# A change to a kernel

A Trainium2 kernel in Tile for eight cores. Each change is traced through the code before it is run; then its result is given, and at the end why.

## The inputs

From the reference program:

~~~python
D_MODEL = 1024
BATCH = 1
SEQ = 256
DEPTH = 2
GRID_W = 64
CTX_LEN = 256
EPS = 1e-6
N_MOD = 9
D_FF = 2816
CONV_A_W = 256
CONV_A_K = 3
SGU_W = 256
SGU_GROUPS = 4
SGU_GROUP_W = SGU_W // SGU_GROUPS
CHUNK = 128
DA_HEADS = 4
DA_HEAD_DIM = 64
DA_W = DA_HEADS * 2 * DA_HEAD_DIM
ROPE_BASE = 10000.0
ROPE_NF = DA_HEAD_DIM // 4
Q_BLOCK = 128
CONF_W = 256
CONF_K = 31
N_BRANCH = 4
A_OFF = 0
B_OFF = A_OFF + 3 * CONV_A_W
Q_OFF = B_OFF + 2 * SGU_W
K_OFF = Q_OFF + DA_W
V_OFF = K_OFF + DA_W
D_OFF = V_OFF + DA_W
G_OFF = D_OFF + 2 * CONF_W
IN_COLS = G_OFF + N_BRANCH * D_MODEL
kernel_name = "hybrid_gated_mixers_dit_block"
_drawn_inputs = setup_float32
def setup_float32(seed: int = 0) -> dict:
    key = jax.random.key(0)
    ks = iter(jax.random.split(key, 32))
    def nrm(shape, scale):
        return scale * jax.random.normal(next(ks), shape, jnp.float32)
    L, D = DEPTH, D_MODEL
    return {
        "x": nrm((BATCH, SEQ, D), 1.0),
        "c": nrm((BATCH, D), 1.0),
        "ctx": nrm((BATCH, CTX_LEN, D), 1.0),
        "c_ctx": nrm((D,), 1.0),
        "w_ada": nrm((L, D, N_MOD * D), 0.5 * D ** -0.5),
        "b_ada": nrm((L, N_MOD * D), 0.02),
        "norm_g": 1.0 + nrm((L, 3, D), 0.02),
        "ffn1_w1": nrm((L, D, D_FF), D ** -0.5),
        "ffn1_w3": nrm((L, D, D_FF), D ** -0.5),
        "ffn1_w2": nrm((L, D_FF, D), D_FF ** -0.5),
        "ffn2_w1": nrm((L, D, D_FF), D ** -0.5),
        "ffn2_w3": nrm((L, D, D_FF), D ** -0.5),
        "ffn2_w2": nrm((L, D_FF, D), D_FF ** -0.5),
        "w_in": nrm((L, D, IN_COLS), D ** -0.5),
        "conv_a_w": nrm((L, CONV_A_K, CONV_A_W), CONV_A_K ** -0.5),
        "w_a_out": nrm((L, CONV_A_W, D), CONV_A_W ** -0.5),
        "sgu_w": nrm((L, SGU_GROUPS, CHUNK, CHUNK), CHUNK ** -0.5),
        "sgu_b": nrm((L, SGU_GROUPS, CHUNK), 0.02),
        "w_b_out": nrm((L, SGU_W, D), SGU_W ** -0.5),
        "lam_p": nrm((L, 4, DA_HEAD_DIM), 0.1),
        "subln_g": 1.0 + nrm((L, 2 * DA_HEAD_DIM), 0.02),
        "w_c_out": nrm((L, DA_W, D), DA_W ** -0.5),
        "conf_dw": nrm((L, CONF_K, CONF_W), CONF_K ** -0.5),
        "conf_db": nrm((L, CONF_W), 0.02),
        "conf_ln_g": 1.0 + nrm((L, CONF_W), 0.02),
        "conf_ln_b": nrm((L, CONF_W), 0.02),
        "w_d_out": nrm((L, CONF_W, D), CONF_W ** -0.5),
        "w_o": nrm((L, D, D), D ** -0.5),
        "final_g": 1.0 + nrm((D,), 0.02),
    }
def setup_float32(seed=0):
    import zlib
    import numpy as np
    out = dict(_drawn_inputs(seed))
    spreads = {}
    factors = {'norm_g': 4.042,
     'sgu_b': 41.232,
     'lam_p': 8.0,
     'subln_g': 64.0,
     'conf_db': 55.934,
     'conf_ln_g': 64.0,
     'conf_ln_b': 64.0,
     'final_g': 7.633}
    for name, (base, spread) in spreads.items():
        noise = np.random.default_rng([zlib.crc32(name.encode()), seed]).standard_normal(out[name].shape)
        drawn = base * np.exp(spread * noise) if base else spread * noise
        out[name] = jnp.asarray(drawn.astype(out[name].dtype))
    for name, factor in factors.items():
        out[name] = (out[name] * factor).astype(out[name].dtype)
    return out
def setup_inputs():
    return {k: jnp.asarray(v).astype(jnp.bfloat16) for k, v in setup_float32(0).items()}
~~~

## The kernel

This version passes the check below. Parts that the changes do not touch are left out, as marked.

~~~python
import math
import ml_dtypes
import numpy as np
import concourse.bass as bass
from concourse import mybir
from concourse.kernels.custom_comms.mesh import tile_mesh_einops_device
F32 = mybir.dt.float32
I32 = mybir.dt.int32
BF = mybir.dt.bfloat16
HF = mybir.dt.float16
ACT = mybir.ActivationFunctionType
OP = mybir.AluOpType
# ... lines 13 to 16 left out
D_FF_LOC = 352
MT = [(0, 128), (128, 128), (256, 96)]
# ... lines 19 to 34 left out
def _tables():
    d = np.arange(128)
    axis, half, f = (d % 64) // 32, (d % 32) // 16, d % 16
    inv = (10000.0 ** (-np.arange(16, dtype=np.float64) / 16)).astype(np.float32)
    t = np.arange(256)
    pos = np.stack([t // 64, t % 64]).astype(np.float32)
    ang = pos[axis] * inv[f][:, None]
    cs = np.concatenate([np.cos(ang), np.sin(ang)], axis=1).astype(np.float32)
    rot = np.zeros((128, 128), np.float32)
    for i in range(128):
        if half[i] == 0:
            rot[i + 16, i] = -1.0
        else:
            rot[i - 16, i] = 1.0
    mats = np.concatenate([np.eye(128, dtype=np.float32), rot], axis=1).astype(ml_dtypes.bfloat16)
    return cs, mats
def kernel(tc, ins, outs):
    nc = tc.nc
    V, S, T = nc.vector, nc.scalar, nc.tensor
    pid = nc.partition_id()
    hi, j01 = pid // 2, pid % 2
    from contextlib import ExitStack
    SYNC = mybir.DependencyInfo(mybir.DependencyClass.Sync, mybir.DependencyReason.DATA)
    with ExitStack() as es:
        cp = es.enter_context(tc.sbuf_pool(name="const", bufs=1))
        wp = es.enter_context(tc.sbuf_pool(name="wts", bufs=1))
        ap = es.enter_context(tc.sbuf_pool(name="act", bufs=1))
        pp = es.enter_context(tc.psum_pool(name="ps", bufs=8))
        def bank(dt=F32, n=512, tag="mm", bufs=5):
            return pp.tile([128, n], dt, name=tag, tag=tag, bufs=bufs)
        def small(dt=F32, n=512):
            return bank(dt, n, tag="sm", bufs=3)
        W = {}
        loadq = []
        def want(us, key, out, in_):
            loadq.append((us, key, out, in_))
        def issue(after=None):
            us, _, out, in_ = loadq.pop(0)
            ld = nc.sync.dma_start(out=out, in_=in_)
            if after is not None:
                tc.add_manual_dep(ld.ins, after.ins.name, SYNC, reason="load after an exchange")
            return us
        def need(key):
            while any(e[1] == key for e in loadq):
                issue()
        def release(us, after=None):
            while loadq and us >= 0.5 * loadq[0][0]:
                us -= issue(after)
        cs_np, mats_np = _tables()
        cs_d = nc.inline_tensor(cs_np, name="rope_cs")
        mats_d = nc.inline_tensor(mats_np, name="id_rot")
        cin = cp.tile([128, 2], BF, name="cin")
        xin = ap.tile([64, 1024], BF, name="xin", tag="w4", bufs=1)
        mats = cp.tile([128, 256], BF, name="mats")
        ident, rotm = mats[:, 0:128], mats[:, 128:256]
        stage = ap.tile([56, 128], BF, name="stage", tag="o")
        stageb = ap.tile([72, 2, 128], BF, name="stageb", tag="osq")
        stage3 = ap.tile([124, 128], BF, name="stage3", tag="o1")
        nc.scalar.dma_start(out=cin[:, 0:1], in_=ins["c"][:, :].rearrange("o p -> p o"))
        nc.scalar.dma_start(out=cin[:, 1:2], in_=ins["c_ctx"][:].unsqueeze(1))
        nc.scalar.dma_start(out=xin[32:64, :], in_=ins["ctx"][0, :, :])
        nc.scalar.dma_start(out=xin[0:32, :], in_=ins["x"][0, :, :])
        nc.gpsimd.dma_start(out=mats[:], in_=mats_d[:])
        nc.gpsimd.dma_start(out=stage[0:48, :], in_=ins["norm_g"].rearrange("l i (k c) -> (l i k) c", c=128))
        nc.gpsimd.dma_start(out=stageb[:], in_=ins["b_ada"].rearrange("l (i c) -> i l c", c=128))
        nc.gpsimd.dma_start(out=stage3[:], in_=ins["conf_dw"].rearrange("l k (t c) -> (l k t) c", c=128))
        nc.gpsimd.dma_start(out=stage[48:56, :], in_=ins["final_g"].rearrange("(k c) -> k c", c=128))
        ada_w = {}
        def want_ada(l, i):
            rest = list(loadq)
            del loadq[:]
# ... lines 106 to 109 left out
            loadq.extend(rest)
        def want_ffn(l, n):
            w1 = wp.tile([128, 8, D_FF_LOC], BF, name="w1", tag="w1", bufs=2)
            w3 = wp.tile([128, 8, D_FF_LOC], BF, name="w3", tag="w3", bufs=2)
            w2 = wp.tile([128, 3, 1024], BF, name="w2", tag="w2", bufs=2)
            for w, m in ((w1, "_w1"), (w3, "_w3")):
# ... lines 116 to 120 left out
            W[n, l] = (w1, w3, w2)
        def want_mix(l):
# ... lines 123 to 149 left out
            W["mix", l] = (wc, wd, wb, wa, wg, wbo, wo)
        stage2 = cp.tile([20, 128], BF, name="stage2")
        lamb = cp.tile([128, 2, 4, 64], BF, name="lamb")
        wsn = cp.tile([128, 2, 2, 128], BF, name="wsn")
        sgb = cp.tile([1, 2, 2, 128], BF, name="sgb")
        ones_r = cp.tile([1, 64], BF, name="ones_r")
        V.memset(ones_r[:], 1.0)
        csT = cp.tile([128, 2, 256], F32, name="csT")
# ... lines 158 to 160 left out
        def want_vectors():
# ... lines 162 to 164 left out
            want(0.1, "vec", sgb[:], ins["sgu_b"][:, bass.ds(j01 * 2, 2), :].unsqueeze(0))
# ... lines 166 to 168 left out
        want_ffn(0, "ffn1")
        want_ada(0, 0)
        release(4.5)
        ones_d = cp.tile([128, 128], BF, name="ones_d")
        V.memset(ones_d[:], 1.0 / 1024)
        ones_c = cp.tile([128, 128], BF, name="ones_c")
        V.memset(ones_c[:], 1.0 / 256)
        epsr = cp.tile([1, 192], F32, name="epsr")
        V.memset(epsr[:, 0:128], EPS)
        V.memset(epsr[:, 128:192], 1.0)
        identh = cp.tile([128, 128], HF, name="identh")
        V.tensor_copy(out=identh[:], in_=ident)
        sc0 = cp.tile([128, 2], F32, name="sc0")
        S.activation(out=sc0[:], in_=cin[:], func=ACT.Tanh, scale=0.5)
        V.scalar_tensor_tensor(out=sc0[:], in0=sc0[:], scalar=1.0, in1=cin[:], op0=OP.add, op1=OP.mult)
        sc = cp.tile([128, 2], HF, name="sc")
        V.tensor_scalar(out=sc[:], in0=sc0[:], scalar1=0.5, scalar2=None, op0=OP.mult)
        xr = []
        es.enter_context(tc.manual_schedule(engines={mybir.EngineType.PE}))
        for s in range(2):
            xr.append(cp.tile([128, 8, 32], F32, name=f"xr{s}"))
        def load_residual():
            tp = small(BF, 1024)
            for k in range(8):
                T.transpose(out=tp[:, 64 * k : 64 * k + 64], in_=xin[:, 128 * k : 128 * k + 128], identity=ident[0:64, 0:64])
            tpv = tp[:, 0:512].rearrange("p (k s t) -> p s k t", k=8, s=2)
            V.tensor_copy(out=xr[1][:], in_=tpv[:, 1])
            S.copy(out=xr[0][:], in_=tpv[:, 0])
        vecT = cp.tile([128, 56], F32, name="vecT")
        vecB = cp.tile([128, 2, 72], F32, name="vecB")
        dwT = cp.tile([128, 124], F32, name="dwT")
        def load_vectors():
            tp = small(BF, 1024)
            for l in range(2):
                T.transpose(out=tp[:, 72 * l : 72 * l + 72], in_=stageb[:, l, :], identity=ident[0:72, 0:72])
            V.tensor_scalar(out=vecB[:].rearrange("p l i -> p (l i)"), in0=tp[:, 0:144], scalar1=1.0, scalar2=None, op0=OP.mult)
            tp = small(BF, 1024)
            T.transpose(out=tp[:, 0:56], in_=stage[:], identity=ident[0:56, 0:56])
            T.transpose(out=tp[:, 128:252], in_=stage3[:], identity=ident[0:124, 0:124])
            V.tensor_copy(out=vecT[:], in_=tp[:, 0:56])
            V.tensor_scalar(out=dwT[:], in0=tp[:, 128:252], scalar1=0.5, scalar2=None, op0=OP.mult)
        def g_of(i):
            return vecT[:, 8 * i : 8 * i + 8]
        def rsqrt(v, shape, tag, hook=None):
            y = ap.tile(shape, F32, name="rs_y", tag=tag + "y")
            z = ap.tile(shape, F32, name="rs_z", tag=tag + "z")
            t = ap.tile(shape, F32, name="rs_t", tag=tag + "t")
            u = ap.tile(shape, F32, name="rs_u", tag=tag + "u")
            V.tensor_scalar(out=y[:].bitcast(I32), in0=v.bitcast(I32), scalar1=-0.5, scalar2=float(0x5F300000), op0=OP.mult, op1=OP.add)
            V.tensor_tensor(out=t[:], in0=v, in1=y[:], op=OP.mult)
            V.tensor_scalar(out=z[:], in0=y[:], scalar1=RS_C, scalar2=None, op0=OP.mult)
            V.tensor_tensor(out=u[:], in0=t[:], in1=y[:], op=OP.mult)
            if hook:
                hook()
            V.scalar_tensor_tensor(out=t[:], in0=u[:], scalar=RS_A, in1=u[:], op0=OP.add, op1=OP.mult)
            V.scalar_tensor_tensor(out=z[:], in0=t[:], scalar=RS_B, in1=z[:], op0=OP.add, op1=OP.mult)
            return z
        def add_eps(ps, n):
            T.matmul(out=ps[:, 0:n], lhsT=epsr[0:1, 0:128], rhs=epsr[0:1, 128 : 128 + n], start=True, stop=False)
        def allgather(dst, src, stream):
            tile_mesh_einops_device(tc, dst, src, repeat="R p f -> S p R f", replica_groups=GROUPS, stream=stream)
        def alltoall(dst, src, stream):
            tile_mesh_einops_device(tc, dst, src, rearrange="R p S f -> S p R f", replica_groups=GROUPS, stream=stream)
        mods, nrm, gate = {}, {}, {}
        MV = [cp.tile([128, 72, 2], F32, name=f"mods{l}") for l in range(2)]
        for l in range(2):
            for j in range(9):
                mods[l, j] = MV[l][:, 8 * j : 8 * j + 8, :]
        def ada(l, g):
            n, js = 3, range(3 * g, 3 * g + 3)
            ps = small()
            for a, j in enumerate(js):
                need(("ada", l, j))
                for k in range(8):
                    c = 16 * a + 2 * k
                    x_ = T.matmul(out=ps[:, c : c + 2], lhsT=ada_w[l, j][:, 128 * k : 128 * k + 128], rhs=sc[:], start=True, stop=True)
# ... lines 245 to 247 left out
            allgather(mg[:], m[:].rearrange("p a s -> p (a s)"), "m")
# ... lines 249 to 251 left out
        def ada_fin():
            l, g, mg = pend_mod[0]
            c = slice(24 * g, 24 * g + 24)
            V.tensor_reduce(out=MV[l][:, c, :].rearrange("p a s -> p (a s)"), in_=mg[:].rearrange("p r f -> p f r"), axis=AX.X, op=OP.add)
            V.tensor_tensor(out=MV[l][:, c, :], in0=MV[l][:, c, :], in1=vecB[:, l, c].unsqueeze(2).broadcast_to([128, 24, 2]), op=OP.add)
            mod_scales(l, g)
            mod_gates(l, g)
        def mod_scales(l, i):
            a = cp.tile([128, 8, 2], F32, name=f"na{l}{i}")
            V.scalar_tensor_tensor(
                out=a[:], in0=mods[l, 3 * i + 1], scalar=1.0, in1=g_of(3 * l + i).unsqueeze(2).broadcast_to([128, 8, 2]),
                op0=OP.add, op1=OP.mult,
            )
            nrm[l, i] = a
        def mod_gates(l, i):
            g = cp.tile([128, 8, 2], F32, name=f"gt{l}{i}")
            V.tensor_scalar(out=g[:], in0=mods[l, 3 * i + 2], scalar1=(0.5 if i == 1 else 0.25), scalar2=None, op0=OP.mult)
            gate[l, i] = g
        def bt(a, s):
            return a[:, :, s : s + 1].broadcast_to([128, 8, 32])
        def bk(r):
            return r.unsqueeze(1).broadcast_to([128, 8, 32])
        SN = ("x", "c")
        st_ps, st_sq, st_xa = {}, {}, {}
        def square(s):
            sq = ap.tile([128, 8, 32], BF, name="sq", tag=f"sq{s}")
            S.activation(out=sq[:], in_=xr[s][:], func=ACT.Square)
            st_sq[s] = sq
        def mean_sq(s):
            ps = small()
            add_eps(ps, 32)
            for k in range(8):
                T.matmul(out=ps[:, 0:32], lhsT=ones_d[:], rhs=st_sq[s][:, k, :], start=False, stop=(k == 7))
            return rsqrt(ps[:, 0:32], [128, 32], f"rn{s}")
        def scaled(s, a):
            xa = ap.tile([128, 8, 32], F32, name="xa", tag=f"xa{s}")
            V.tensor_tensor(out=xa[:], in0=xr[s][:], in1=a, op=OP.mult)
            st_xa[s] = xa
        HB = {}
        def gather(l, i, s, h):
            if i == 1:
                dst = HB["m", l][:, BASE[s] : BASE[s] + 8, :]
            else:
                hb = ap.tile([128, 8, 256], HF, name="hb", tag=f"hp{s}")
                HB[l, i, s] = hb
                dst = hb[:]
            allgather(dst, h[:].rearrange("p k t -> p (k t)"), SN[s])
        def norm_out(l, i, s):
            return h_out(l, i, s, mean_sq(s)[:])
        def h_out(l, i, s, r):
            xa = st_xa[s]
            V.tensor_tensor(out=xa[:], in0=xa[:], in1=bk(r), op=OP.mult)
            h = ap.tile([128, 8, 32], HF, name="h", tag=f"h{s}")
            x_ = V.tensor_tensor(out=h[:], in0=xa[:], in1=bt(mods[l, 3 * i], s), op=OP.add)
            gather(l, i, s, h)
            return x_
        RB = {}
        def project_rs(l, i, s, klist, act=False, hook=None):
            part = ap.tile([128, 8, 8, 32], HF, name="part", tag=f"hp{s}")
            first = None
            for ft in range(8):
                ps = bank()
                if hook and ft == 3:
                    hook()
                for n, (lhs, rhs) in enumerate(klist):
                    mm = T.matmul(out=ps[:, 0:256], lhsT=lhs(ft), rhs=rhs, start=(n == 0), stop=(n == len(klist) - 1))
                    first = first or mm
                src = ps[:, 0:256].rearrange("p (c t) -> p c t", c=8)
                g = gate[l, i][:, ft, s : s + 1]
                if act or (ft < 7 if len(klist) > 1 else ft % 2 == 0):
                    S.activation(out=part[:, :, ft, :], in_=src, func=ACT.Copy, scale=g)
                else:
                    V.tensor_scalar(out=part[:, :, ft, :], in0=src, scalar1=g, scalar2=None, op0=OP.mult)
            rb = ap.tile([128, 8, 256], HF, name="rb", tag=f"rb{s}", bufs=1)
# ... lines 326 to 332 stand in the diff
            for r in range(8):
# ... lines 334 to 342 stand in the diff
            w1, w3, _ = W["ffn1" if i == 0 else "ffn2", l]
            need(("ffn1" if i == 0 else "ffn2", l))
            hb = HB[l, i, s]
            if m == 0:
                HID[s] = ap.tile([128, 3, 256], HF, name="hid", tag=f"hid{s}")
            hid = HID[s]
            o, n = MT[m]
            first = None
            t = ap.tile([128, 256], F32, name="ff_t", tag="ff_t", bufs=2)
            for a, w in enumerate((w1, w3)):
                ps = bank()
                for k in range(8):
                    mm = T.matmul(
                        out=ps[0:n, 0:256], lhsT=w[:, k, o : o + n],
# ... lines 357 to 363 stand in the diff
                            diag_part(ndiag[0] - 1, 5 if ndiag[0] == 1 else 6)
                    V.scalar_tensor_tensor(out=t[0:n, :], in0=t[0:n, :], scalar=1.0, in1=ps[0:n, 0:256], op0=OP.add, op1=OP.mult)
                    if hook:
                        hook()
                else:
                    V.tensor_tensor(out=hid[0:n, m, :], in0=t[0:n, :], in1=ps[0:n, 0:256], op=OP.mult)
            return first
        def down(l, i, s, hook=None):
            need(("w2", "ffn1" if i == 0 else "ffn2", l))
            w2 = W["ffn1" if i == 0 else "ffn2", l][2]
            hid = HID[s]
            return project_rs(l, i, s, [
                ((lambda ft, m=m, n=n: w2[0:n, m, 128 * ft : 128 * ft + 128]), hid[0:n, m, :])
                for m, (o, n) in enumerate(MT)
            ], hook=hook)
        lam_init = [0.8 - 0.6 * math.exp(-0.3 * l) for l in range(2)]
        lam = cp.tile([128, 2], F32, name="lam")
        subg = cp.tile([128, 2], F32, name="subg")
        lnh = cp.tile([128, 8], F32, name="lnh")
        wsT = cp.tile([128, 4, 128], BF, name="wsT")
        vecU = cp.tile([128, 20], F32, name="vecU")
        def late_setup_b():
            need("vec")
            tp = small(BF, 1024)
            T.transpose(out=tp[:, 0:20], in_=stage2[:], identity=ident[0:20, 0:20])
            V.tensor_copy(out=vecU[:], in_=tp[:, 0:20])
            V.tensor_scalar(out=lnh[:], in0=vecU[:, 4:12], scalar1=0.5, scalar2=None, op0=OP.mult)
            lprod = cp.tile([128, 4, 64], F32, name="lprod")
            lv = lamb[:].rearrange("p l (a b) d -> p (l a) b d", b=2)
            V.tensor_tensor(out=lprod[:], in0=lv[:, :, 0, :], in1=lv[:, :, 1, :], op=OP.mult)
            lsum = cp.tile([128, 4], F32, name="lsum")
            V.tensor_reduce(out=lsum[:], in_=lprod[:], axis=AX.X, op=OP.add)
            S.activation(out=lsum[:], in_=lsum[:], func=ACT.Exp)
            for l in range(2):
                V.scalar_tensor_tensor(
                    out=lam[:, l : l + 1], in0=lsum[:, 2 * l : 2 * l + 1], scalar=lam_init[l],
                    in1=lsum[:, 2 * l + 1 : 2 * l + 2], op0=OP.add, op1=OP.subtract,
                )
                V.tensor_scalar(out=subg[:, l : l + 1], in0=vecU[:, 12 + l : 13 + l], scalar1=1.0 - lam_init[l], scalar2=None, op0=OP.mult)
            tp = small(BF, 1024)
            for i in range(4):
                T.transpose(out=tp[:, 128 * i : 128 * i + 128], in_=wsn[:, i // 2, i % 2, :], identity=ident)
            V.tensor_copy(out=wsT[:].rearrange("p a b -> p (a b)"), in_=tp[:, 0:512])
        o_eps = cp.tile([128, 129], F32, name="o_eps")
        V.memset(o_eps[:, 128:129], math.sqrt(128 * EPS))
        DG = {}
        dgA = cp.tile([128, 2, 3, 128], BF, name="dgA")
        def diag_a():
            for l in range(2):
                for k in range(3):
                    c = 14 + 3 * l + k
                    S.activation(out=dgA[:, l, k, :], in_=ident, func=ACT.Copy, scale=vecU[:, c : c + 1])
        def diag_part(l, n):
# ... lines 417 to 420 left out
            for i in range(lo, hi_):
                t, k = i // 31, i % 31
                c = l * 62 + k * 2 + t
                S.activation(out=dg[:, t, k, :], in_=ident, func=ACT.Copy, scale=dwT[:, c : c + 1])
        def diag_dve(l, n):
            dg, lo = DG[l]
            DG[l][1] = hi_ = min(62, lo + n)
            for i in range(lo, hi_):
                t, k = i // 31, i % 31
                c = l * 62 + k * 2 + t
                V.tensor_scalar(out=dg[:, t, k, :], in0=ident, scalar1=dwT[:, c : c + 1], scalar2=None, op0=OP.mult)
        BASE = (1, 10)
        def mixer(l):
            last = l == 1
            wc, wd, wb, wa, wg, wbo, wo = W["mix", l]
            hM = HB["m", l]
# ... lines 437 to 442 left out
            qk = ap.tile([128, 2, 2, 256], HF, name="qk", tag="qk", bufs=1)
            vall = ap.tile([128, 4, 128], HF, name="vall", tag="vall", bufs=1)
            q_my = ap.tile([128, 2, 128], HF, name="q_my", tag="q_my", bufs=1)
            send1 = ap.tile([128, 384], HF, name="send1", tag="send1", bufs=1)
            send2 = ap.tile([128, 128], HF, name="send2", tag="send2", bufs=1)
            sendd = ap.tile([128, 128], HF, name="sendd", tag="sendd", bufs=1)
            tgt = ap.tile([128, 2, 4, 256], HF, name="tg", tag="tg", bufs=1)
            ST = {}
            def qk_(s):
                need(("wc", l))
                first = None
                pss = {}
                raw = None if s else ap.tile([128, 2, 256], HF, name="qkraw", tag="qkraw", bufs=1)
                t1 = None if s else ap.tile([128, 2, 256], F32, name="rp1", tag="rp1", bufs=1)
                for a in ((1,) if (last and s) else (1, 0)):
                    ps = bank()
                    for k in range(8):
                        mm = T.matmul(out=ps[:, 0:256], lhsT=wc[:, k, a, :], rhs=hs(s, k), start=(k == 0), stop=(k == 7))
                        first = first or mm
                    if s and a:
                        S.copy(out=qk[:, 1, 1, :], in_=ps[:, 0:256])
                    elif s:
                        V.tensor_scalar(out=q_my[:, 1, :], in0=ps[:, bass.ds(j01 * 128, 128)], scalar1=-0.125, scalar2=None, op0=OP.mult)
                    else:
                        S.copy(out=raw[:, a], in_=ps[:, 0:256])
                        nc.gpsimd.tensor_tensor(out=t1[:, a], in0=raw[:, a], in1=csT[:, 0, :], op=OP.mult)
                ST["raw"], ST["t1"] = raw, t1
                return first
            def vv(s):
                pv = bank()
                for k in range(8):
                    T.matmul(out=pv[:, 0:256], lhsT=wc[:, k, 2, :], rhs=hs(s, k), start=(k == 0), stop=(k == 7))
                vT = ap.tile([128, 256], HF, name="vT", tag="vT")
                x_ = S.copy(out=vT[:], in_=pv[:, 0:256])
                ST["vT", s] = vT
                return x_
            def rope():
                pr = bank()
                T.matmul(out=pr[:], lhsT=rotm, rhs=ST["raw"][:].rearrange("p a t -> p (a t)"), start=True, stop=True)
                t2 = ap.tile([128, 2, 256], F32, name="rp2", tag="rp2", bufs=1)
                V.tensor_tensor(out=t2[:], in0=pr[:].rearrange("p (a t) -> p a t", a=2), in1=csT[:, 1:2, :].broadcast_to([128, 2, 256]), op=OP.mult)
                V.tensor_tensor(out=qk[:, :, 0, :], in0=ST["t1"][:], in1=t2[:], op=OP.add)
                V.tensor_scalar(out=q_my[:, 0, :], in0=qk[:, 0, 0, bass.ds(j01 * 128, 128)], scalar1=-0.125, scalar2=None, op0=OP.mult)
            def vtr(s):
                vT = ST["vT", s]
                pt = small(HF, 1024)
                for c in range(2):
                    x_ = T.transpose(out=pt[:, 128 * c : 128 * c + 128], in_=vT[:, 128 * c : 128 * c + 128], identity=identh[:])
                S.copy(out=vall[:, 2 * s : 2 * s + 2, :].rearrange("p a b -> p (a b)"), in_=pt[:, 0:256])
                return x_
            def scores(s):
# ... lines 494 to 497 left out
                for m in range(2):
                    ps = bank()
                    r = slice(64 * m, 64 * m + 64)
                    rhs = qk[r, 1, 1, :] if s else qk[r, 1, :, :]
                    T.matmul(out=ps[:, 0:keys], lhsT=q_my[r, s, :], rhs=rhs, start=True, stop=True)
                    pss.append(ps)
                for m in range(2):
                    V.tensor_reduce(out=mx[:, m : m + 1], in_=pss[m][:, 0:keys], axis=AX.X, op=OP.min)
                    p = ap.tile([128, 512], BF, name="prob", tag=f"prob{m}")
                    S.activation(
                        out=p[:, 0:keys], in_=pss[m][:, 0:keys], func=ACT.Exp, scale=-1.0,
                        bias=mx[:, m : m + 1], accum_out=ls[:, m : m + 1],
# ... lines 510 to 512 left out
            def attn_t(s):
                nk = 2 if s else 4
                aT = []
                for m in range(2):
                    a = ST["P", s][m]
                    pt = bank(BF, 1024)
                    for k in range(nk):
                        T.transpose(out=pt[:, 128 * k : 128 * k + 128], in_=a[:, 128 * k : 128 * k + 128], identity=ident)
                    t = ap.tile([128, 512], BF, name="aT", tag=f"aT{m}")
                    (V.tensor_copy if m == 0 else S.copy)(out=t[:, 0 : 128 * nk], in_=pt[:, 0 : 128 * nk])
# ... lines 523 to 528 left out
            def pv(s):
                first = None
# ... lines 531 to 533 left out
                for m in (1, 0):
                    p = small()
                    for k in range(nk):
                        x_ = T.matmul(out=p[:, 0:128], lhsT=aT[m][:, 128 * k : 128 * k + 128], rhs=vall[:, 2 * s + k, :], start=(k == 0), stop=(k == nk - 1))
                        first = first or x_
                    po.append(p)
                o1 = ap.tile([128, 128], F32, name="o1", tag="o1")
                S.activation(out=o1[:], in_=po[0][:, 0:128], func=ACT.Copy, scale=rl[:, 1:2])
# ... lines 542 to 545 left out
                S.activation(out=junk[:], in_=o[:], func=ACT.Square, scale=128.0**-0.5, accum_out=ss[:])
                r = rsqrt(ss[:], [128, 1], f"ro{s}")
                on = ap.tile([128, 128], HF, name="on", tag="on")
                V.tensor_scalar(out=on[:], in0=o[:, 0:128], scalar1=r[:], scalar2=None, op0=OP.mult)
                ST["on", s] = on
                return first
            def otr(s):
                pt = small(HF, 1024)
                T.transpose(out=pt[:, 0:128], in_=ST["on", s][:], identity=identh[:])
                V.tensor_scalar(out=send1[:, 256:384] if s else send2[:], in0=pt[:, 0:128], scalar1=subg[:, l : l + 1], scalar2=None, op0=OP.mult)
# ... lines 556 to 594 left out
            def d_var():
# ... lines 596 to 602 left out
                th = ap.tile([128, 2, 64], F32, name="d_th", tag="d_th")
# ... lines 604 to 611 left out
            def b_up():
# ... lines 613 to 619 left out
                a = ap.tile([128, 384], F32, name="ge_a", tag="ge_a", bufs=1)
# ... lines 621 to 629 left out
                V.tensor_scalar(out=mv[:, 1:2], in0=mv[:, 1:2], scalar1=4 * EPS, scalar2=None, op0=OP.add)
                r = rsqrt(mv[:, 1:2], [128, 1], "rb")
                vn = ap.tile([128, 128], HF, name="b_vn", tag="b_vn", bufs=1)
                V.tensor_scalar(out=vn[:], in0=uv[:, bass.ds(j01 * 128, 128)], scalar1=mv[:, 0:1], scalar2=r[:], op0=OP.subtract, op1=OP.mult)
                ST["uv"], ST["vn"] = uv, vn
            def b_gate():
                uv, vn = ST["uv"], ST["vn"]
                ps = small()
                for g in range(2):
                    o = ps[64 * g : 64 * g + 64, 0:128]
                    T.matmul(out=o, lhsT=ones_r[:], rhs=sgb[:, l, g, :], start=True, stop=False)
                    T.matmul(out=o, lhsT=vn[:, 64 * g : 64 * g + 64], rhs=wsT[:, 2 * l + g, :], start=False, stop=True)
                V.scalar_tensor_tensor(out=send1[:, 128:256], in0=ps[:, 0:128], scalar=0.5, in1=uv[:, 256:384], op0=OP.mult, op1=OP.mult)
            def a_all():
                need(("wa", l))
                w6f = ST["w6"]
                ps = bank()
                for i, c0, n, lo in ((1, 0, 130, 31), (2, 130, 130, 31), (0, 260, 128, 32)):
                    for k in range(8):
                        T.matmul(out=ps[:, c0 : c0 + n], lhsT=wa[:, k, i, :], rhs=w6f[:, k, lo : lo + n], start=(k == 0), stop=(k == 7))
                cg = ap.tile([128, 130], F32, name="a_c", tag="a_c", bufs=1)
                S.copy(out=cg[:], in_=ps[:, 0:130])
                u = ap.tile([128, 130], HF, name="a_u", tag="a_u", bufs=1)
                V.tensor_tensor(out=u[:], in0=cg[:], in1=ps[:, 130:260], op=OP.mult)
                bg = ap.tile([128, 128], F32, name="a_b", tag="a_b", bufs=1)
                S.copy(out=bg[:], in_=ps[:, 260:388])
                ST["u"], ST["bg"] = u, bg
            def a_conv():
                ps = small()
                for k in range(3):
                    T.matmul(out=ps[:, 0:128], lhsT=dgA[:, l, k, :], rhs=ST["u"][:, k : k + 128], start=(k == 0), stop=(k == 2))
                V.tensor_tensor(out=send1[:, 0:128], in0=ST["bg"][:], in1=ps[:, 0:128], op=OP.mult)
            def gates(s, i2):
                need(("wg", l))
                ps = bank()
                first = None
                for u2 in range(2):
                    i = 2 * i2 + u2
                    for k in range(8):
                        mm = T.matmul(out=ps[:, 256 * u2 : 256 * u2 + 256], lhsT=wg[:, k, i, :], rhs=hs(s, k), start=(k == 0), stop=(k == 7))
                        first = first or mm
                S.activation(out=tgt[:, s, 2 * i2 : 2 * i2 + 2, :].rearrange("p a t -> p (a t)"), in_=ps[:], func=ACT.Tanh, scale=0.5)
                return first
            def branch_ag1():
                n = 256 if last else 384
                br = ap.tile([128, 8, n], HF, name="br1", tag="br1", bufs=1)
                allgather(br[:], send1[:, 0:n], "m")
                ST["br1"] = br
            def branch_agd():
                br = ap.tile([128, 8, 128], HF, name="brd", tag="brd", bufs=1)
                allgather(br[:], sendd[:], "c")
                ST["brd"] = br
            def branch_ag2():
                br = ap.tile([128, 8, 128], HF, name="br2", tag="br2", bufs=1)
                allgather(br[:], send2[:], "m2")
                ST["br2"] = br
            def sums(ps, c, kl):
                first = None
                for n, (lhs, rhs) in enumerate(kl):
                    x_ = T.matmul(out=ps[:, c : c + 256], lhsT=lhs, rhs=rhs, start=(n == 0), stop=(n == len(kl) - 1))
                    first = first or x_
                return first
            def merge_ab(s):
                need(("wbo", l))
# ... lines 694 to 700 left out
                m = ap.tile([128, 512], HF, name="mrg", tag="mrg")
                V.scalar_tensor_tensor(
                    out=m[:], in0=tgt[:, s, 0:2, :].rearrange("p a t -> p (a t)"), scalar=1.0, in1=ps[:], op0=OP.add, op1=OP.mult,
                )
                mg = ap.tile([128, 256], HF, name="mgd", tag=f"mgd{s}", bufs=1)
                V.tensor_tensor(out=mg[:], in0=m[:, 0:256], in1=m[:, 256:512], op=OP.add)
                ST["mg", s] = mg
                return x_
            def merge_one(s, i, kl):
                ps = small()
                x_ = sums(ps, 0, kl)
                m = ap.tile([128, 256], HF, name="mr1", tag="mr1")
                V.scalar_tensor_tensor(out=m[:], in0=tgt[:, s, i, :], scalar=1.0, in1=ps[:, 0:256], op0=OP.add, op1=OP.mult)
                mg = ST["mg", s]
                V.tensor_tensor(out=mg[:], in0=mg[:], in1=m[:], op=OP.add)
                return x_
            def merge_d(s):
                return merge_one(s, 3, [(wbo[:, 8 + t, :], ST["brd"][:, 4 * s : 4 * s + 4, 64 * t : 64 * t + 64]) for t in range(2)])
            def merge_c(s):
# ... lines 720 to 723 left out
            def proj(s, act=False):
                need(("wo", l))
                mg = ST["mg", s]
                return project_rs(l, 1, s, [((lambda ft: wo[:, 128 * ft : 128 * ft + 128]), mg[:])], act)
            fn = dict(qk=qk_, vv=vv, rope=rope, vtr=vtr, scores=scores, attn_t=attn_t, pv=pv, otr=otr, windows=windows, d_up=d_up,
                      d_conv=d_conv, d_mean=d_mean, d_var=d_var, b_up=b_up, b_gate=b_gate, a_all=a_all, gates=gates,
                      branch_ag1=branch_ag1, branch_agd=branch_agd, branch_ag2=branch_ag2, a_conv=a_conv,
                      merge_ab=merge_ab, merge_c=merge_c, merge_d=merge_d, proj=proj)
            return fn
        hM_ = ap.tile([128, 19, 256], HF, name="hM", tag="hM", bufs=1)
        for p in (0, 9, 18):
            nc.gpsimd.memset(hM_[:, p, :], 0.0)
        HB["m", 0] = HB["m", 1] = hM_
        X, C = 0, 1
        a = ada(0, 0)
        release(2.1, a)
        load_residual()
        for s in (C, X):
            square(s)
        load_vectors()
        ps = small()
        for s in (C, X):
            add_eps(ps[:, 32 * s : 32 * s + 32], 32)
            for k in range(8):
                T.matmul(out=ps[:, 32 * s : 32 * s + 32], lhsT=ones_d[:], rhs=st_sq[s][:, k, :], start=False, stop=(k == 7))
        with tc.manual_schedule(engines={mybir.EngineType.DVE}):
            ada_fin()
            scaled(C, bt(nrm[0, 0], C))
            r2 = rsqrt(ps[:, 0:64], [128, 64], "r2", lambda: scaled(X, bt(nrm[0, 0], X)))
            for s in (C, X):
                h_out(0, 0, s, r2[:, 32 * s : 32 * s + 32])
        diag_part(0, 20)
        wu = small()
        for _ in range(9):
            T.matmul(out=wu[:], lhsT=ident, rhs=W["ffn1", 0][0][:, 0:4, 0:128], start=True, stop=True)
        want_vectors()
        want_mix(0)
        want_ffn(0, "ffn2")
        ndiag[0] = 1
        u = up(0, 0, C, 0)
        release(2.1, u)
        want_ada(0, 1)
        up(0, 0, C, 1)
        release(8.9, u)
        up(0, 0, C, 2)
        ada(0, 1)
        down(0, 0, C)
# ... lines 771 to 774 left out
        up(0, 0, X, 1, lambda: release(5.8, reduce_upd(0, 0, C, (0, 1))))
        up(0, 0, X, 2, lambda: norm_out(0, 1, C))
# ... lines 777 to 779 left out
        u = m["qk"](C)
        release(4.8, u)
        reduce_upd(0, 0, X, (0, 1))
        m["scores"](C)
        d = norm_out(0, 1, X)
        with tc.issue_after(d.ins):
            diag_dve(0, 62)
        m["vv"](C)
        m["attn_t"](C)
        m["vtr"](C)
        m["gates"](C, 0)
        m["windows"]()
        u = m["pv"](C)
# ... lines 793 to 799 stand in the diff
        m["otr"](C)
        m["a_all"]()
        m["scores"](X)
        m["vv"](X)
        m["d_conv"](0)
        m["vtr"](X)
        m["d_conv"](1)
        m["a_conv"]()
        m["d_mean"]()
        m["attn_t"](X)
# ... lines 810 to 841 stand in the diff
                up(l, i, b, 0)
            u = up(l, i, a, 0)
            release(3.5 if pre else 5, u)
            if pre:
                d = pre[0]()
                release(3, d)
            up(l, i, a, 1)
            mid(0)
            up(l, i, a, 2, pre[1] if pre else None)
            down(l, i, a)
            mid(1)
            if early:
                u = up(l, i, b, 1)
                release(3.5, u)
                up(l, i, b, 2, lambda: release(4, reduce_upd(l, i, a, nxt)))
                down(l, i, b, lambda: norm_out(*nxt, a))
            else:
                u = up(l, i, b, 0)
                release(3.5, u)
                up(l, i, b, 1, lambda: release(4, reduce_upd(l, i, a, nxt)))
                up(l, i, b, 2, lambda: norm_out(*nxt, a))
# ... lines 863 to 871 left out
                ada(1, 1)
        ndiag[0] = 2
        ffn_pair(0, 2, (X, C), None, (1, 0), mid0)
        want_ada(1, 2)
        want_ffn(1, "ffn2")
        def mid1(p):
            if p == 1:
                ada_fin()
            if p == 2:
# ... lines 881 to 893 stand in the diff
        m["b_up"]()
# ... lines 895 to 904 stand in the diff
        m["b_gate"]()
        m["branch_ag1"]()
# ... lines 907 to 944 stand in the diff
~~~

## The check

Each version is built for the chip and then run in the instruction-level simulator with its race detector on. The run must end, and the outputs must be finite and agree with the reference within bounds. A version can fail by a data race, a semaphore race, a deadlock, NaN or inf, wrong values, a read of memory that it has not written, or a refusal by the build. The simulator fills memory that was never written with NaN and refuses most reads of bytes that still belong to an earlier tile. Tile gives a tile its slot at its first write; tiles of one tag take their slots in the order in which the code first writes them, while other ready work may be reordered; a deadlock over slots is found when the kernel is built.

## Change 1, to the kernel above

~~~diff
--- before.py
+++ after.py
@@ -326,7 +326,7 @@
             alltoall(rb[:], part[:].rearrange("p c f t -> p c (f t)"), SN[s])
             RB[s] = rb
             return first
-        def reduce_upd(l, i, s, nxt):
+        def reduce_upd(l, i, s, nxt, lazy=False):
             rb = RB[s]
             ps = small()
             first = None
@@ -334,9 +334,44 @@
                 mm = T.matmul(out=ps[:, 0:256], lhsT=ident, rhs=rb[:, r, :], start=(r == 0), stop=(r == 7))
                 first = first or mm
             V.tensor_tensor(out=xr[s][:], in0=xr[s][:], in1=ps[:, 0:256].rearrange("p (k t) -> p k t", k=8), op=OP.add)
+            if lazy:
+                h = ap.tile([128, 8, 32], BF, name="h", tag=f"h{s}")
+                V.tensor_tensor(out=h[:], in0=xr[s][:], in1=bt(nrm[nxt], s), op=OP.mult)
+                square(s)
+                hb = ap.tile([128, 8, 256], BF, name="hb", tag=f"hp{s}")
+                HB[nxt[0], nxt[1], s] = hb
+                allgather(hb[:], h[:].rearrange("p k t -> p (k t)"), SN[s])
+                return first
             square(s)
-            scaled(s, g_of(6).unsqueeze(2).broadcast_to([128, 8, 32]) if nxt is None else bt(nrm[nxt], s))
+            scaled(s, bt(nrm[nxt], s))
             return first
+        LZ = {}
+        def lazy_r(l, i, s):
+            r = mean_sq(s)
+            rg = ap.tile([128, 8, 32], F32, name="rg", tag="ge_a")
+            allgather(rg[:], r[:], "m2")
+            LZ[l, i, s] = rg
+        def lazy_bias(l, i, s):
+            w1, w3, _ = W["ffn2", l]
+            need(("ffn2", l))
+            sh = ap.tile([128, 8], HF, name="sh", tag="sh")
+            V.tensor_copy(out=sh[:], in_=mods[l, 3 * i][:, :, s])
+            ps = small()
+            for a, w in enumerate((w1, w3)):
+                for m, (o, n) in enumerate(MT):
+                    c = 3 * a + m
+                    for k in range(8):
+                        T.matmul(out=ps[0:n, c : c + 1], lhsT=w[:, k, o : o + n], rhs=sh[:, k : k + 1], start=(k == 0), stop=(k == 7))
+            b = ap.tile([128, 9], F32, name="lzb", tag="lzb")
+            for o, n, c in ((0, 128, (0, 2)), (0, 128, (3, 5)), (0, 96, (2, 3)), (0, 96, (5, 6))):
+                V.tensor_copy(out=b[0:n, c[0] : c[1]], in_=ps[0:n, c[0] : c[1]])
+            V.tensor_scalar(out=b[:, 6:8], in0=b[:, 0:2], scalar1=0.5, scalar2=None, op0=OP.mult)
+            V.tensor_scalar(out=b[0:96, 8:9], in0=b[0:96, 2:3], scalar1=0.5, scalar2=None, op0=OP.mult)
+            LZ["b", l, i, s] = b
+        def warm(n):
+            ps = small()
+            for _ in range(n):
+                T.matmul(out=ps[:], lhsT=ident, rhs=wsT[:].rearrange("p a b -> p (a b)"), start=True, stop=True)
         HID = {}
         ndiag = [0]
         def up(l, i, s, m, hook=None):
@@ -357,7 +392,22 @@
                         rhs=hb[:, :, 32 * k : 32 * k + 32], start=(k == 0), stop=(k == 7),
                     )
                     first = first or mm
-                if a == 0:
+                if (l, i, s) in LZ:
+                    rg = LZ[l, i, s][:].rearrange("p r t -> p (r t)")[0:n, :]
+                    b = LZ["b", l, i, s]
+                    if a == 0:
+                        th = ap.tile([128, 256], F32, name="ff_u", tag="rp1")
+                        V.tensor_tensor(out=t[0:n, :], in0=ps[0:n, 0:256], in1=rg, op=OP.mult)
+                        S.activation(out=th[0:n, :], in_=t[0:n, :], func=ACT.Tanh, scale=0.5, bias=b[0:n, 6 + m : 7 + m])
+                        S.activation(out=t[0:n, :], in_=t[0:n, :], func=ACT.Identity, bias=b[0:n, m : m + 1])
+                        V.scalar_tensor_tensor(out=t[0:n, :], in0=th[0:n, :], scalar=1.0, in1=t[0:n, :], op0=OP.add, op1=OP.mult)
+                        if hook:
+                            hook()
+                    else:
+                        z = ap.tile([128, 256], F32, name="ff_v", tag="rp2")
+                        V.tensor_tensor(out=z[0:n, :], in0=ps[0:n, 0:256], in1=rg, op=OP.mult)
+                        V.scalar_tensor_tensor(out=hid[0:n, m, :], in0=z[0:n, :], scalar=b[0:n, 3 + m : 4 + m], in1=t[0:n, :], op0=OP.add, op1=OP.mult)
+                elif a == 0:
                     th = S.activation(out=t[0:n, :], in_=ps[0:n, 0:256], func=ACT.Tanh, scale=0.5)
                     if ndiag[0]:
                         with tc.issue_after(th.ins):
@@ -793,7 +843,7 @@
         release(6, u)
         u = m["qk"](X)
         want_ada(0, 2)
-        release(11.8, u)
+        release(7.6, u)
         m["d_up"]()
         m["rope"]()
         m["b_up"]()
@@ -810,32 +860,34 @@
         m["b_gate"]()
         m["branch_ag1"]()
         m["pv"](X)
+        m["d_var"]()
         m["gates"](X, 0)
-        m["d_var"]()
-        m["branch_agd"]()
-        m["gates"](X, 1)
         m["otr"](X)
         m["branch_ag2"]()
+        m["branch_agd"]()
         ada(0, 2)
+        m["gates"](X, 1)
+        u = m["gates"](C, 1)
+        release(2.2, u)
         m["merge_ab"](X)
+        m["merge_c"](X)
+        m["merge_d"](X)
+        m["proj"](X)
+        u = m["merge_ab"](C)
+        release(2.2, u)
         want_ffn(1, "ffn1")
         want_mix(1)
         want_ada(1, 0)
-        u = m["gates"](C, 1)
-        release(3.3, u)
-        m["merge_d"](X)
-        m["merge_c"](X)
-        m["merge_ab"](C)
-        m["proj"](X)
         ada_fin()
         m["merge_c"](C)
         m["merge_d"](C)
+        lazy_bias(0, 2, X)
         m["proj"](C)
-        d = reduce_upd(0, 1, X, (0, 2))
-        release(2.2, d)
-        norm_out(0, 2, X)
+        reduce_upd(0, 1, X, (0, 2), True)
+        lazy_r(0, 2, X)
         reduce_upd(0, 1, C, (0, 2))
         norm_out(0, 2, C)
+        warm(3)
         def ffn_pair(l, i, order, pre, nxt, mid=lambda p: None, early=False):
             a, b = order
             if early:
@@ -881,13 +933,13 @@
                 ada(1, 2)
                 ada_fin()
         ffn_pair(1, 0, (X, C), (lambda: reduce_upd(0, 2, C, (1, 0)), lambda: norm_out(1, 0, C)), (1, 1), mid1)
-        print([(e[0], e[1]) for e in loadq])
         diag_part(1, 62)
         ndiag[0] = 0
         m = mixer(1)
         m["windows"]()
         u = m["qk"](X)
         d = reduce_upd(1, 0, C, (1, 1))
+        release(6, d)
         m["d_up"]()
         norm_out(1, 1, C)
         m["rope"]()
@@ -895,10 +947,10 @@
         m["a_all"]()
         u = m["vv"](X)
         m["d_conv"](0)
-        m["qk"](C)
+        u = m["qk"](C)
+        release(3, u)
         m["scores"](X)
         u = m["vv"](C)
-        release(5, u)
         m["vtr"](X)
         m["d_conv"](1)
         m["a_conv"]()
@@ -907,38 +959,51 @@
         m["vtr"](C)
         m["attn_t"](X)
         m["d_mean"]()
-        m["gates"](X, 0)
         m["pv"](X)
         m["d_var"]()
+        u = m["gates"](X, 0)
+        release(100, u)
+        m["otr"](X)
+        m["branch_ag2"]()
         m["branch_agd"]()
         m["gates"](X, 1)
         m["merge_ab"](X)
-        m["otr"](X)
-        m["branch_ag2"]()
-        u = m["merge_d"](X)
-        release(100, u)
+        lazy_bias(1, 2, X)
         m["merge_c"](X)
+        m["merge_d"](X)
         m["proj"](X)
-        reduce_upd(1, 1, X, (1, 2))
-        norm_out(1, 2, X)
+        warm(7)
+        reduce_upd(1, 1, X, (1, 2), True)
+        warm(2)
+        lazy_r(1, 2, X)
+        warm(4)
         for k in range(3):
             up(1, 2, X, k)
         down(1, 2, X)
-        reduce_upd(1, 2, X, None)
-        r = mean_sq(0)
-        xo = ap.tile([128, 8, 32], BF, name="xo", tag="xo", bufs=1)
-        V.tensor_tensor(out=xo[:], in0=st_xa[0][:], in1=bk(r[:]), op=OP.mult)
+        warm(7)
+        rb = RB[X]
+        ps = small()
+        for r in range(8):
+            T.matmul(out=ps[:, 0:256], lhsT=ident, rhs=rb[:, r, :], start=(r == 0), stop=(r == 7))
+        V.tensor_tensor(out=xr[X][:], in0=xr[X][:], in1=ps[:, 0:256].rearrange("p (k t) -> p k t", k=8), op=OP.add)
+        square(X)
+        xo = ap.tile([128, 2, 4, 32], BF, name="xo", tag="xo", bufs=1)
+        V.tensor_tensor(
+            out=xo[:].rearrange("p a k t -> p k a t"), in0=xr[X][:].rearrange("p (k a) t -> p k a t", a=2),
+            in1=g_of(6).rearrange("p (k a) -> p k a", a=2).unsqueeze(3).broadcast_to([128, 4, 2, 32]), op=OP.mult,
+        )
+        ps = small()
+        T.matmul(out=ps[:, 0:1], lhsT=epsr[0:1, 0:128], rhs=epsr[0:1, 128:129], start=True, stop=False)
+        for k in range(8):
+            T.matmul(out=ps[:, 0:1], lhsT=st_sq[X][:, k : k + 1, :].broadcast_to([128, 4, 32]), rhs=ones_d[:, 0:1], start=False, stop=(k == 7))
         pt = small(BF, 1024)
         for a in range(2):
-            T.transpose(
-                out=pt[:, 128 * a : 128 * a + 128], in_=xo[:, 4 * a : 4 * a + 4, :].rearrange("p k t -> p (k t)"), identity=ident
-            )
+            T.transpose(out=pt[:, 128 * a : 128 * a + 128], in_=xo[:, a].rearrange("p k t -> p (k t)"), identity=ident)
+        r = rsqrt(ps[:, 0:1], [128, 1], "rf")
         fo = ap.tile([128, 256], BF, name="fo", tag="fo")
-        V.tensor_copy(out=fo[:], in_=pt[:, 0:256])
+        V.tensor_scalar(out=fo[:], in0=pt[:, 0:256], scalar1=r[:], scalar2=None, op0=OP.mult)
         fin = ap.tile([128, 8, 256], BF, name="fin", tag="br1")
         allgather(fin[:], fo[:], "x")
-        ov = outs[0][0].rearrange("(r t) (a k f) -> k t r a f", r=8, a=2, k=4)
+        ov = outs[0][0].rearrange("(r t) (k c) -> k t r c", r=8, k=4)
         for k in range(4):
-            eng = (nc.sync, nc.scalar)[k % 2]
-            for a in range(2):
-                eng.dma_start(out=ov[k, :, :, a, :], in_=fin[32 * k : 32 * k + 32, :, 128 * a : 128 * a + 128])
+            (nc.sync, nc.scalar)[k % 2].dma_start(out=ov[k], in_=fin[32 * k : 32 * k + 32, :, :])
~~~

### Trace

1. The hunks in the diff's order.
- `reduce_upd` gains `lazy`: an unnormalised BF `h` (tag `h{s}`), BF `hb` (tag `hp{s}`), stream `x`. The `nxt is None` arm goes.
- New `lazy_r`: `rg` F32 [128,8,32], tag `ge_a`, stream `m2`.
- New `lazy_bias`: `sh`, `lzb`, one small bank.
- New `warm`: a small bank that nothing reads.
- `up` gets a branch with `ff_u` (tag `rp1`) and `ff_v` (tag `rp2`).
- The mixer 0 tail is reordered, and the load releases move.
- Mixer 1 is reordered likewise. The final norm is rebuilt: `xo` [128,2,4,32], a sum in `ps[:, 0:1]`, `rf` tags, and one output DMA per k.

2. Is the algebra of the deferred norm right? The old input is `xr*a*r + shift`. The new `h` is `xr*a`, and r depends only on the token. So w.T @ input equals `r*(w.T @ h) + w.T @ shift`. `lazy_bias` sums k = 0..7 of `w[:, k, o:o+n]` against `sh[:, k]`, the same D layout as `rhs=hb[:, :, 32k:32k+32]`. Each core holds all of D for its 32 tokens, so neither sum lacks a part.

3. Do the bias columns match? c = 3a+m. For a=0, m=0 it is column 0; for m=2, column 2, partitions 0..95; for a=1, m=2, column 5. The copies cover 0:2 and 3:5 on 128 partitions, 2 and 5 on 96. Column 6+m is half of column m; for m=2, `b[0:96, 8:9]`. `up` reads b[0:n] with n=96 at m=2, so the never-written rows 96..127 of columns 2, 5 and 8 stay unread. Tanh gets 0.5*t + 0.5*b, Identity gives t+b, then (th+1)*(t+b), then times (z+b3). This is the form of the old path, so the 0.25 gate still holds.

4. Six column groups times `start=True` share one bank. The Trainium skill's PSUM page says a first matmul clears the written-bits, not the data, of the bank. Each column's eight matmuls finish before the next column starts, so no open group is cut. Columns 0,1,3,4 are written on all 128 partitions, and DVE reads only those.

5. Does `rg` have the right token order? `mean_sq` gives the same row on all partitions, since `ones_d` has 128 equal columns. The gather makes [p, R, 32], flattened to R*32+t. The `up` output columns are (R, t) too. At R=7, t=31 both give column 255.

6. Could shared tags deadlock or be overwritten? `ge_a` is [128,384] F32 and its users lie in `b_up`, written before `lazy_r(0,2,X)`; `up(0,2,X,*)` reads `rg` before mixer 1's `b_up` writes the slot again. `rp1` and `rp2` (2048 bytes) hold 1024-byte tiles; `rope` is their last earlier reader in both layers, and `qk(C)` makes no t1. In `up`, `ff_u` is last read by the DVE product before the next m writes it. `hp0`: part of proj(X), then hb, then part of down, in code order.

7. Are the mods ready? In mixer 0, `ada(0,2)` and `ada_fin()` precede `lazy_bias(0,2,X)` and the lazy update that reads `nrm[0,2]`. In layer 1, `mid1` runs `ada(1,2)` and `ada_fin()` before mixer 1. `st_sq` comes from `square(s)` inside the lazy arm. `st_xa` is not read on that path.

8. Could `need(("ffn2", 0))` pull mixer 1 weights over ones still to be read, such as `wo` before `proj(C)`? `want_ada(1,0)` puts its entries in front, then any leftovers of ffn2 of layer 0, then ffn1 of layer 1, then mix 1. `need` stops once the ffn2 keys are out, before any mix 1 entry. The ada entries reuse tiles whose printed last user `ada(0,2)` is past. The third w1 tile takes the slot of ffn1 layer 0, already read. `release(100, u)` in mixer 1 can issue ffn2 of layer 1 into the slot of ffn2 layer 0, whose readers are over. Each release's `u` is a matmul earlier in PE order than the consumers after it. The slot counts of the mix tiles are on left-out lines.

9. Reordered branches. `merge_ab(X)` in layer 0 follows gates(X,0) and (X,1) and creates `ST["mg"]`; merge_c(X) then has `br2`, merge_d(X) has `brd`. C has gates(C,1) before merge_c(C) and merge_d(C). In layer 1, `d_var` precedes `branch_agd`, `otr` precedes `branch_ag2`, and both precede their merges. All cores issue each stream in the same order.

10. `warm` reads `wsT`, written by `late_setup_b`, whose product mixer 0's `b_gate` already uses. It writes 512 fp32 columns, one bank, and frees its slot after the last matmul. PE order is manual, and no held small tile waits behind it.

11. The final norm. Epsilon comes from [1,128] by [1,1]. Then `st_sq[X][:, k:k+1, :].broadcast_to([128,4,32])` as stationary gives 128 columns (j,t), so partition 32j+t holds mean square of token t. A stationary operand of two free dims, one with step 0, is new. The Trainium skill's SBUF page puts only the partition dim under a fixed step; later dims are ordinary element steps. 4*32 = 128 columns is legal. Whether the builder wants a flat `lhsT` stays a small risk.

12. Output order. `xo[:, a, k]` holds chunk 2k+a, from `(k a)`; g is split likewise. Transpose a puts token t of chunk 2k+a at partition 32k+t, columns 128a..128a+127. D index is 256k+128a+f. `ov` splits D as (k c), c=256: k=3, a=1, f=127 gives 1023. `fin[32k:32k+32]` is [32,8,256], matching t r c. The `xo` product has three free dims at most on each operand. The scalar `r` is [128,1] F32, and fo is written in SBUF from one PSUM input.

13. Precision: `h` drops from fp16 to bf16 in ffn2 of X, in both layers. Weights are bf16 already, and the value range is safe since bf16 has fp32's exponent. The extra rounding is about 0.2–0.4 % per element and averages over 1024 terms.

14. Diagonals: the lazy path skips `diag_part`, and `diag_part(1, 62)` before mixer 1 fills the rest, capped as in `diag_dve`'s `min(62, ...)`.

15. Weighing up: no certain fault appears. The riskiest new access is the broadcast stationary operand, closed by its 128-column size and plain element steps. Next is `rg` in the `ge_a` slot, closed by the code order of `b_up` and `up`. The forecast is a pass, with some doubt over the builder and left-out lines.

Verdict before the run: it passes the check (chance of passing: 80 in 100).

### Result

The version was refused by the build.

~~~text
AssertionError: matmul: the stationary operand (lhsT) lowers to [[256, 128], [0, 4], [1, 32]], which must be a [K, M] pattern with exactly one free dimension (got 3 dims including the partition dim); slice or rearrange lhsT so its free dims merge (the compiler back end: "RHS AP can only have one free dimension")
~~~

## Trying a fix

The message refuses a stationary operand of `[[256, 128], [0, 4], [1, 32]]`: row step 256 over 128 partitions, then step 0 four times, then 32 unit steps. It comes from the final norm's new `lhsT=st_sq[X][:, k : k + 1, :].broadcast_to([128, 4, 32])`. `st_sq[X]` is [128, 8, 32], so its row is 256 elements. A repeat of step 0 cannot merge with the 32 tokens, leaving two free dims where `lhsT` may have one. Step 11 counted the 128 columns rightly and called this form legal, leaving only a small risk. A repair can lay the four copies out in memory, so that each k has 128 adjacent elements. Vector operands may repeat by step 0, as `bk` does, so the squaring itself can write them. No other printed `lhsT` repeats a dim.

~~~diff
--- before.py
+++ after.py
@@ -987,5 +987,7 @@
             T.matmul(out=ps[:, 0:256], lhsT=ident, rhs=rb[:, r, :], start=(r == 0), stop=(r == 7))
         V.tensor_tensor(out=xr[X][:], in0=xr[X][:], in1=ps[:, 0:256].rearrange("p (k t) -> p k t", k=8), op=OP.add)
-        square(X)
+        sq4 = ap.tile([128, 8, 4, 32], BF, name="sq4", tag="rp1")
+        xb = xr[X][:].unsqueeze(2).broadcast_to([128, 8, 4, 32])
+        V.tensor_tensor(out=sq4[:], in0=xb, in1=xb, op=OP.mult)
         xo = ap.tile([128, 2, 4, 32], BF, name="xo", tag="xo", bufs=1)
         V.tensor_tensor(
@@ -996,5 +998,5 @@
         T.matmul(out=ps[:, 0:1], lhsT=epsr[0:1, 0:128], rhs=epsr[0:1, 128:129], start=True, stop=False)
         for k in range(8):
-            T.matmul(out=ps[:, 0:1], lhsT=st_sq[X][:, k : k + 1, :].broadcast_to([128, 4, 32]), rhs=ones_d[:, 0:1], start=False, stop=(k == 7))
+            T.matmul(out=ps[:, 0:1], lhsT=sq4[:, k].rearrange("p j t -> p (j t)"), rhs=ones_d[:, 0:1], start=False, stop=(k == 7))
         pt = small(BF, 1024)
         for a in range(2):
~~~

`sq4[:, k]` is contiguous, so (j t) merges into one free dim of 128 and partition 32j+t still gets token t. The tile takes 8*4*32*2 = 2048 bytes, exactly the `rp1` slot, whose last user `ff_u` is read before `down(1, 2, X)`. Its product has three free dims, as the `xo` product built just after it. The remaining doubt is a second fault that the refusal hid, in scheduling, the exchanges or the deferred norm's values. Chance of passing: 75 in 100.

The patched version passed the check.

The run confirms that a copied-out, mergeable operand cures the refusal, and that the deferred norm and the new output order pass with it; the patched version was not run on a chip. The four copies are real data, so the matmuls take the same sums from a stationary operand laid out flat. It gives up the ScalarE Square here: VectorE does the squaring instead, over four times the elements, and the tile first waits for the `rp1` slot.

## Why change 1 failed

The rule comes from the build: the free dims of a stationary operand must merge into one, and a dim of step 0 beside a dim of step 1 cannot. Before the change the final norm went through `mean_sq`, where `ones_d[:]` was the stationary operand and the squares were the `rhs`. The change swapped the two, to get one sum per partition, and so put the broadcast on the side that the rule binds.

On a chip. The build refuses this version, so no program exists and nothing reaches a chip.

The trace in hindsight. Step 11 reached the very line and let it through: "4*32 = 128 columns is legal. Whether the builder wants a flat `lhsT` stays a small risk." It leaned on the SBUF page's account of later dims as element steps, which describes engine operands in general. The step held the column count against its limit; it also named the two free dims, but did not hold them against any limit. Step 15 then called the operand closed by the same argument. Apart from this fault, the end of step 4 is wrong that DVE reads only columns 0, 1, 3 and 4: the copies in `lazy_bias` also read columns 2 and 5, on the 96 partitions that are written, so no harm follows.

The printed code gave a sign. The stationary operands printed in the passing version have one free dim once merged: `w[:, k, o : o + n]`, `ones_d[:]`, `wo[:, 128 * ft : 128 * ft + 128]`. The operand `hb[:, :, 32 * k : 32 * k + 32]`, whose two free dims do not merge, stands only as `rhs`. Writing the new pattern out beside these would have shown the difference. The patched version keeps the sum and gives it an operand of the printed kind.

To carry over. When a change gives a matmul a new `lhsT`, write out its [step, count] list and check that the free dims merge into one; a broadcast dim of step 0 beside a dim of step 1 does not, even when the column count is legal.
